# A change to a kernel

A Trainium2 kernel in Tile for eight cores. Each change is traced through the code before it is run; then its result is given, and at the end why.

## The inputs

From the reference program:

~~~python
D_MODEL = 2048
BATCH = 1
SEQ = 1024
DEPTH = 1
N_MIXERS = 4
MIX_WIDTH = D_MODEL
RMS_EPS = 1e-6
NEG_INF = -1e30
S5_GROUP = 16
S5_GROUPS = MIX_WIDTH // S5_GROUP
S5_STATE = 64
S5_DT_MIN = 1e-3
S5_DT_MAX = 1e-1
DIFF_HEADS = 16
DIFF_HEAD_DIM = MIX_WIDTH // (2 * DIFF_HEADS)
Q_BLOCK = 128
MOBA_HEADS = 16
MOBA_HEAD_DIM = MIX_WIDTH // MOBA_HEADS
MOBA_BLOCK = 256
MOBA_TOPK = 3
MOBA_Q_CHUNK = 16
SWA_Q_HEADS = 32
SWA_KV_HEADS = 4
SWA_HEAD_DIM = MIX_WIDTH // SWA_Q_HEADS
SWA_WINDOW = 128
kernel_name = 'hybrid_s5_diff_moba_swa_trunk'
_drawn_inputs = setup_float32
def setup_float32(seed: int = 0) -> dict:
    key = jax.random.key(0)
    ks = jax.random.split(key, 32)
    f32 = jnp.float32
    d, e = D_MODEL, MIX_WIDTH
    n_a, n_b, n_c, n_d = (_n_layers_of(0), _n_layers_of(1), _n_layers_of(2), _n_layers_of(3))
    g, p, c = S5_GROUPS, S5_STATE, S5_GROUP
    def nrm(k, shape, scale):
        return jax.random.normal(k, shape, f32) * scale
    swa_cols = SWA_Q_HEADS * SWA_HEAD_DIM + 2 * SWA_KV_HEADS * SWA_HEAD_DIM + e
    n_idx = jnp.arange(p, dtype=f32)
    return {
        'x': nrm(ks[0], (BATCH, SEQ, d), 1.0),
        'pre_norm': 1.0 + nrm(ks[1], (DEPTH, d), 0.02),
        'post_norm': 1.0 + nrm(ks[2], (DEPTH, d), 0.02),
        's5_w_in': nrm(ks[3], (n_a, d, 2 * e), d ** -0.5),
        's5_a_re': -0.5 + nrm(ks[4], (n_a, g, p), 0.01),
        's5_a_im': math.pi * n_idx + nrm(ks[5], (n_a, g, p), 0.01),
        's5_log_dt': jax.random.uniform(ks[6], (n_a, g), f32, math.log(S5_DT_MIN), math.log(S5_DT_MAX)),
        's5_b_re': nrm(ks[7], (n_a, g, p, c), (2 * c) ** -0.5),
        's5_b_im': nrm(ks[8], (n_a, g, p, c), (2 * c) ** -0.5),
        's5_c_re': nrm(ks[9], (n_a, g, c, p), 0.5),
        's5_c_im': nrm(ks[10], (n_a, g, c, p), 0.5),
        's5_d': nrm(ks[11], (n_a, e), 1.0),
        's5_w_glu': nrm(ks[12], (n_a, e, e), e ** -0.5),
        's5_b_glu': nrm(ks[13], (n_a, e), 0.01),
        's5_w_out': nrm(ks[14], (n_a, e, d), e ** -0.5),
        'diff_w_in': nrm(ks[15], (n_b, d, 4 * e), d ** -0.5),
        'diff_lq1': nrm(ks[16], (n_b, DIFF_HEAD_DIM), 0.1),
        'diff_lk1': nrm(ks[17], (n_b, DIFF_HEAD_DIM), 0.1),
        'diff_lq2': nrm(ks[18], (n_b, DIFF_HEAD_DIM), 0.1),
        'diff_lk2': nrm(ks[19], (n_b, DIFF_HEAD_DIM), 0.1),
        'diff_subln': 1.0 + nrm(ks[20], (n_b, 2 * DIFF_HEAD_DIM), 0.02),
        'diff_w_out': nrm(ks[21], (n_b, e, d), e ** -0.5),
        'moba_w_in': nrm(ks[22], (n_c, d, 4 * e), d ** -0.5),
        'moba_w_out': nrm(ks[23], (n_c, e, d), e ** -0.5),
        'swa_w_in': nrm(ks[24], (n_d, d, swa_cols), d ** -0.5),
        'swa_sinks': nrm(ks[25], (n_d, SWA_Q_HEADS), 0.5),
        'swa_w_out': nrm(ks[26], (n_d, e, d), e ** -0.5),
    }
def setup_float32(seed=0):
    import zlib
    import numpy as np
    out = dict(_drawn_inputs(seed))
    spreads = {}
    factors = {'post_norm': 3.904, 's5_a_re': 8.0, 's5_b_glu': 8.0}
    for name, (base, spread) in spreads.items():
        noise = np.random.default_rng([zlib.crc32(name.encode()), seed]).standard_normal(out[name].shape)
        drawn = base * np.exp(spread * noise) if base else spread * noise
        out[name] = jnp.asarray(drawn.astype(out[name].dtype))
    for name, factor in factors.items():
        out[name] = (out[name] * factor).astype(out[name].dtype)
    return out
def setup_inputs():
    return {k: jnp.asarray(v).astype(jnp.bfloat16) for k, v in setup_float32(0).items()}
~~~

## The kernel

This version passes the check below.

~~~python
import math
import ml_dtypes
import numpy as np
from concourse import bass, mybir
from concourse.libnrt import PhysicalAddress, get_dma_mask_from_physical, logical_to_physical_core_id
AF = mybir.ActivationFunctionType
OP = mybir.AluOpType
BF = mybir.dt.bfloat16
F32 = mybir.dt.float32
CORES = ("core_a", "core_b", "hbm")
GROUPS = [list(range(8))]
P = 128
EPS = 1e-6
MAGIC = 12582912.0
TWO_PI = 6.283185
N_LO = -7
PW = 258
PIECES = (1, 1, 2, 4, 4, 2, 2)
def input_shard_spec():
    return {
        "s5_a_re": (None, CORES, None),
        "s5_a_im": (None, CORES, None),
        "s5_log_dt": (None, CORES),
        "s5_b_re": (None, CORES, None, None),
        "s5_b_im": (None, CORES, None, None),
        "s5_c_re": (None, CORES, None, None),
        "s5_c_im": (None, CORES, None, None),
        "s5_d": (None, CORES),
        "s5_b_glu": (None, CORES),
        "post_norm": (None, CORES),
        "s5_w_glu": (None, None, CORES),
        "s5_w_out": (None, None, CORES),
    }
def _consts():
    i = np.arange(P)
    mask = (i[None, :] // 16 >= i[:, None] // 16).astype(np.float32)
    swap = np.zeros((P, P))
    swap[i, (i + 64) % P] = 1.0
    cb = np.concatenate([np.eye(P), mask, swap, np.ones((P, P))], axis=1).astype(ml_dtypes.bfloat16)
    sg = np.where(i < 64, 1.0, -1.0)[:, None]
    cf = np.concatenate(
        [
            np.tile(np.arange(P), (P, 1)),
            np.tile(np.arange(N_LO, N_LO + 16), (P, 1)),
            sg,
            -sg,
            TWO_PI * sg,
            np.full((P, 1), math.pi / 2),
            np.full((P, 1), EPS),
            np.full((P, 1), -0.5),
        ],
        axis=1,
    ).astype(np.float32)
    return cb, cf
def kernel(tc, ins, outs):
    nc = tc.nc
    with (
        tc.sbuf_pool(name="big", bufs=1) as big,
        tc.sbuf_pool(name="sm", bufs=1) as sm,
        tc.psum_pool(name="psum", bufs=1) as psum,
        tc.manual_schedule(),
    ):
        _body(tc, nc, ins, outs, big, sm, psum)
def _body(tc, nc, ins, outs, big, sm, psum):
    V, S, G, T, SY = nc.vector, nc.scalar, nc.gpsimd, nc.tensor, nc.sync
    def at(off, shape, dt, name):
        return big.tile(shape, dt, name=name, offset=off)
    def K(shape, dt, name, bufs=1):
        return sm.tile(shape, dt, name=name, tag=name, bufs=bufs)
    def ps(tag, bufs=1, dt=F32):
        return psum.tile([P, 512 if dt == F32 else 1024], dt, name=tag, tag=tag, bufs=bufs)
    def tt(out, a, b, op, eng=V):
        eng.tensor_tensor(out=out, in0=a, in1=b, op=op)
    def ts(out, a, s1, o0, s2=None, o1=OP.bypass, eng=V):
        if s2 is None:
            eng.tensor_scalar(out=out, in0=a, scalar1=s1, scalar2=None, op0=o0)
        else:
            eng.tensor_scalar(out=out, in0=a, scalar1=s1, scalar2=s2, op0=o0, op1=o1)
    def bc_in(ap, n):
        return ap.unsqueeze(2).to_broadcast([P, ap.shape[1], n])
    def bc_out(ap, n):
        return ap.unsqueeze(1).to_broadcast([P, n, ap.shape[1]])
    pid = SY.partition_id()
    cb_np, cf_np = _consts()
    cb_d = nc.inline_tensor(cb_np, name="cb")
    cf_d = nc.inline_tensor(cf_np, name="cf")
    w_u = at(0, [P, 16, 256], BF, "w_u")
    w_z = at(8192, [P, 16, 256], BF, "w_z")
    w_g = at(16384, [P, 16, 256], BF, "w_g")
    gT = at(24576, [P, 2, 1024], BF, "gT")
    sz = at(28672, [P, 2, 1024], BF, "sz")
    GA = 32768
    aw = at(GA, [P, 16, 128], F32, "aw")
    ar = at(GA + 8192, [P, 16, 128], F32, "ar")
    prod1 = at(GA + 16384, [P, 16, 128], BF, "prod1")
    prod2 = at(GA + 20480, [P, 16, 128], BF, "prod2")
    BtT = at(GA + 24576, [P, 16, 128], BF, "BtT")
    dD = at(GA + 28672, [P, 16, 128], BF, "dD")
    HA = 65536
    h_all, off = [], HA
    for i, n in enumerate(PIECES):
        w = n * 128 + (2 if i == len(PIECES) - 1 else 0)
        h_all.append(at(off, [P, 8, w], BF, f"h_all{i}"))
        off += 16 * w
    where = [(i, j) for i, n in enumerate(PIECES) for j in range(n)]
    SS = 99328
    x_own = at(SS, [P, 2048], BF, "x_own")
    h_mine = at(SS + 4096, [P, 2050], BF, "h_mine")
    UT = at(SS + 8256, [P, 16, 128], BF, "UT")
    COS = at(SS + 12352, [P, 16, 128], BF, "COS")
    SIN = at(SS + 16448, [P, 16, 128], BF, "SIN")
    ON = at(SS + 20544, [P, 16, 128], BF, "ON")
    O2 = at(SS + 24640, [P, 16, 128], BF, "O2")
    M0 = at(SS + 28736, [P, 16, 128], BF, "M0")
    Bt = at(SS + 32832, [P, 16, 192], BF, "Bt")
    rhoT = at(SS + 38976, [P, 16, 128], F32, "rhoT")
    SW = SS + 47168
    XR = 157056
    xo = XR + 16384
    names = ("wP", "rP", "eP", "sP", "cP", "Pr", "Pi", "BB1", "BB2", "bt1", "bt2")
    wP, rP, eP, sP, cP, Pr, Pi, BB1, BB2, bt1, bt2 = (
        at(xo + 1024 * i, [P, 16, 16], BF if n.startswith("BB") else F32, n) for i, n in enumerate(names)
    )
    BC = at(xo + 11264, [P, 512], BF, "BC")
    C1 = at(xo + 12288, [P, 16, 16], BF, "C1")
    C2 = at(xo + 12800, [P, 16, 16], BF, "C2")
    Er = at(XR, [P, 16, 15, 16], BF, "Er")
    Ei = at(XR + 7680, [P, 16, 15, 16], BF, "Ei")
    CC = at(xo + 14336, [P, 2, 128], BF, "CC")
    cb = K([P, 512], BF, "cb")
    cf = K([P, 150], F32, "cf")
    ident, mask, swap, ones = (cb[:, 128 * j : 128 * j + 128] for j in range(4))
    kio, nvec = cf[:, 0:128], cf[:, 128:144]
    sg, nsg, tpisg, halfpi, epsc, mhalf = (cf[:, 144 + j : 145 + j] for j in range(6))
    prmr = K([16, 5, 128], BF, "prmr")
    prm = K([P, 80], F32, "prm")
    dtb = K([P, 16], BF, "dtb")
    gain_o = K([P, 256], BF, "gain_o")
    zero = K([P, 512], BF, "zero")
    V.memset(zero[:], 0.0)
    S.dma_start(out=cb[:], in_=cb_d[:])
    S.dma_start(out=prmr[:, 2], in_=ins["pre_norm"][0].rearrange("(k p) -> k p", p=P))
    S.dma_start(
        out=prmr[:, 0].rearrange("g (h p) -> g h p", h=2),
        in_=ins["s5_a_re"][0].unsqueeze(1).to_broadcast([16, 2, 64]),
    )
    S.dma_start(
        out=prmr[:, 1].rearrange("g (h p) -> g h p", h=2),
        in_=ins["s5_a_im"][0].unsqueeze(1).to_broadcast([16, 2, 64]),
    )
    S.dma_start(out=dtb[:], in_=ins["s5_log_dt"][0:1, :].to_broadcast([P, 16]))
    G.dma_start(
        out=prmr[:, 3].rearrange("g (t c) -> g t c", t=8),
        in_=ins["s5_d"][0].rearrange("(g c) -> g c", c=16).unsqueeze(1).to_broadcast([16, 8, 16]),
    )
    G.dma_start(out=prmr[0:2, 4], in_=ins["s5_b_glu"][0].rearrange("(h p) -> h p", p=P))
    G.dma_start(out=cf[:], in_=cf_d[:])
    xk = ins["x"][0].rearrange("(k t) d -> k t d", t=8)
    for lo, hi in ((0, 512), (512, 1024), (1024, 2048)):
        SY.dma_start(
            out=x_own[:, lo:hi], in_=xk[:, bass.ds(pid, 1), lo:hi].rearrange("k o d -> k (o d)")
        )
    wiv = ins["s5_w_in"][0].rearrange("(k p) n -> p k n", p=P)
    def load_u(q):
        SY.dma_start(out=w_u[:, 4 * q : 4 * q + 4], in_=wiv[:, 4 * q : 4 * q + 4, bass.ds(pid * 256, 256)])
    def load_b():
        for lo, nm in ((0, "s5_b_re"), (64, "s5_b_im")):
            SY.dma_start(
                out=BC[lo : lo + 64, 0:256].rearrange("p (g c) -> p g c", g=16), in_=ins[nm][0].rearrange("g p c -> p g c")
            )
    def load_c():
        for lo, nm in ((0, "s5_c_re"), (64, "s5_c_im")):
            SY.dma_start(out=CC[:, :, lo : lo + 64], in_=ins[nm][0].rearrange("(h g) c p -> (g c) h p", h=2))
    load_u(0)
    def small(name, n=16):
        return K([P, n], F32, name)
    rho, v8, rA = small("rho"), small("v8"), small("rA", 8)
    lrdt, lrc, v, vr, tmp, mag1 = (small(n) for n in ("lrdt", "lrc", "v", "vr", "tmp", "mag1"))
    den, f1, f2, rden = (small(n) for n in ("den", "f1", "f2", "rden"))
    def prep_exponents():
        tt(lrdt[:], lr, dt[:], OP.mult)
        tt(v[:], li, dt[:], OP.mult)
        ts(lrc[:], lrdt[:], -10.0, OP.max)
        ts(v[:], v[:], 1.0 / (2 * math.pi), OP.mult)
        tt(eP[:], bc_in(lrc[:], 16), bc_out(nvec, 16), OP.mult)
        S.activation(eP[:], eP[:], AF.Exp)
        S.activation(mag1[:], lrdt[:], AF.Exp)
        S.activation(rho[:], lrc[:], AF.Exp, scale=8.0)
        ts(tmp[:], v[:], MAGIC, OP.add, MAGIC, OP.subtract)
        tt(den[:], lr, lr, OP.mult)
        tt(vr[:], v[:], tmp[:], OP.subtract)
        tt(f1[:], li, li, OP.mult)
        tt(wP[:], bc_in(vr[:], 16), bc_out(nvec, 16), OP.mult)
        ts(v8[:], vr[:], 8.0, OP.mult)
        ts(rP[:], wP[:], MAGIC, OP.add, MAGIC, OP.subtract)
        ts(tmp[:], v8[:], MAGIC, OP.add, MAGIC, OP.subtract)
        tt(rP[:], wP[:], rP[:], OP.subtract)
        S.activation(sP[:], rP[:], AF.Sin, scale=TWO_PI)
        S.activation(cP[:], rP[:], AF.Abs)
        S.activation(cP[:], cP[:], AF.Sin, scale=-TWO_PI, bias=halfpi)
        tt(v8[:], v8[:], tmp[:], OP.subtract)
        tt(den[:], den[:], f1[:], OP.add)
        ts(bglh[:], prm[:, 64:66], 0.5, OP.mult)
    def prep_powers():
        tt(aw[:], bc_in(v8[:], 128), bc_out(kio, 16), OP.mult, G)
        ts(ar[:], aw[:], MAGIC, OP.add, MAGIC, OP.subtract, G)
        tt(ar[:], aw[:], ar[:], OP.subtract, G)
        tt(dD[:], bc_out(ident, 16), bc_in(dcol, 128), OP.mult, G)
        G.tensor_copy(rhoT[:], bc_in(rho[:], 128))
        G.memset(rhoT[:, :, 127:128], 0.0)
        V.reciprocal(rden[:], den[:])
        tt(Pr[:], eP[:], cP[:], OP.mult)
        tt(Pi[:], eP[:], sP[:], OP.mult)
        for lo, hi in ((-N_LO, 8 - N_LO), (0, -N_LO)):
            for src, dst in ((Pr, Er), (Pi, Ei)):
                S.activation(dst[:, :, lo:hi], src[:, :, lo:hi].unsqueeze(3).to_broadcast([P, 16, hi - lo, 16]), AF.Copy)
        S.activation(aw[:], ar[:], AF.Abs)
        abr, abi, fr, fi, f3, f4 = (small(n) for n in ("abr", "abi", "fr", "fi", "f3", "f4"))
        tt(abr[:], mag1[:], cP[:, :, 1 - N_LO], OP.mult)
        tt(abi[:], mag1[:], sP[:, :, 1 - N_LO], OP.mult)
        ts(abr[:], abr[:], -1.0, OP.add)
        tt(f2[:], abi[:], li, OP.mult)
        tt(f1[:], abr[:], lr, OP.mult)
        tt(f3[:], abi[:], lr, OP.mult)
        tt(f4[:], abr[:], li, OP.mult)
        tt(fr[:], f1[:], f2[:], OP.add)
        tt(fi[:], f3[:], f4[:], OP.subtract)
        tt(fr[:], fr[:], rden[:], OP.mult)
        tt(fi[:], fi[:], rden[:], OP.mult)
        nsfr, nsfi, nfi = (small(n) for n in ("nsfr", "nsfi", "nfi"))
        ts(nsfr[:], fr[:], nsg, OP.mult)
        ts(nsfi[:], fi[:], nsg, OP.mult)
        ts(nfi[:], fi[:], -1.0, OP.mult)
        return fr, nsfr, nsfi, nfi
    def prep_c():
        pt = ps("tr", 2, BF)
        for hh in range(2):
            T.transpose(pt[:, 128 * hh : 128 * hh + 128], CC[:, hh, :], ident)
        V.tensor_copy(BC[:, 256:512], pt[:, 0:256])
    def prep_bb(fr, nsfr, nsfi, nfi):
        pt = ps("sc", 2)
        T.matmul(pt[:], lhsT=swap, rhs=BC[:], start=True, stop=True)
        g3 = lambda a: a.rearrange("p (g c) -> p g c", g=16)
        B1, B2 = g3(BC[:, 0:256]), g3(pt[:, 0:256])
        tt(bt1[:], bc_in(fr[:], 16), B1, OP.mult)
        tt(bt2[:], bc_in(nsfi[:], 16), B2, OP.mult)
        tt(BB1[:], bt1[:], bt2[:], OP.add)
        tt(bt1[:], bc_in(nfi[:], 16), B1, OP.mult)
        tt(bt2[:], bc_in(nsfr[:], 16), B2, OP.mult)
        tt(BB2[:], bt1[:], bt2[:], OP.add)
        ts(C1[:], g3(BC[:, 256:512]), sg, OP.mult)
        ts(C2[:], g3(pt[:, 256:512]), -1.0, OP.mult)
    def table(out, c1, c2, n0, step):
        i0 = n0 - N_LO
        sl = slice(i0, i0 + 8) if step > 0 else slice(i0, i0 - 8 if i0 - 8 >= 0 else None, -1)
        v4 = [p_[:].rearrange("p g (t c) -> p g t c", t=8) for p_ in (prod1, prod2)]
        for o_, e_, c_ in ((v4[0], Er, c1), (v4[1], Ei, c2)):
            tt(o_, e_[:, :, sl], c_[:].unsqueeze(2).to_broadcast([P, 16, 8, 16]), OP.mult)
        tt(out[:], prod1[:], prod2[:], OP.add)
    def prep_bt():
        for q in range(2):
            pt = ps("tr", 2, BF)
            for j in range(8):
                T.transpose(pt[:, 128 * j : 128 * j + 128], BtT[:, 8 * q + j], ident)
            ptv = pt[:].rearrange("p (g s) -> p g s", g=8)
            S.activation(Bt[:, 8 * q : 8 * q + 8, 64:192], ptv, AF.Copy)
            S.activation(Bt[:, 8 * q : 8 * q + 8, 0:64], ptv[:, :, 64:128], AF.Copy)
    def prep_rot():
        S.activation(COS[:], aw[:], AF.Sin, scale=-TWO_PI, bias=halfpi)
    def prep_rot2():
        S.activation(SIN[:], ar[:], AF.Sin, scale=tpisg)
    warm = ps("sc", 2)
    for _ in range(9):
        T.matmul(warm[:], lhsT=zero[:, 0:128], rhs=zero[:], start=True, stop=True)
    jk = K([P, 1], F32, "jk")
    S.activation(jk[:], zero[:, 0:1], AF.Exp)
    pp = ps("sc", 2, BF)
    for j, n in ((2, 16), (0, 16), (1, 16), (3, 16), (4, 2)):
        T.transpose(pp[:, 16 * j : 16 * j + n], prmr[0:n, j], ident[0:n, 0:n])
    V.tensor_copy(prm[:, 0:66], pp[:, 0:66])
    lr, li, gain_f, dcol = (prm[:, 16 * j : 16 * j + 16] for j in range(4))
    ssq = K([P, 2], F32, "ssq")
    ms = K([P, 1], F32, "ms")
    rst = K([P, 1], F32, "rst")
    dt = K([P, 16], F32, "dt")
    S.activation(dt[:], dtb[:], AF.Exp)
    bglh = K([P, 2], F32, "bglh")
    xt = {}
    for first, n, tag in ((0, 1, "acc0"), (1, 1, "acc1"), (2, 2, "acc2"), (4, 4, "acc3"), (8, 4, "tr"), (12, 4, "tr")):
        xt[first] = ps(tag, 2 if tag == "tr" else 1, BF)
        for j in range(n):
            T.transpose(
                xt[first][:, 128 * j : 128 * j + 128], x_own[:, 128 * (first + j) : 128 * (first + j) + 128], ident
            )
    def h_act(first, n):
        for j in range(n):
            k = first + j
            S.activation(
                h_mine[:, 128 * k : 128 * k + 128], xt[first][:, 128 * j : 128 * j + 128], AF.Copy,
                scale=gain_f[:, k : k + 1],
            )
    def h_dve(first, n):
        V.tensor_tensor(
            out=h_mine[:, 128 * first : 128 * (first + n)].rearrange("p (k c) -> p k c", k=n),
            in0=xt[first][:, 0 : 128 * n].rearrange("p (k c) -> p k c", k=n),
            in1=bc_in(gain_f[:, first : first + n], 128), op=OP.mult,
        )
    with tc.collective(replica_groups=GROUPS, shared_outs=[h[:] for h in h_all], sems=len(PIECES)) as cc:
        def send_h(i):
            k = sum(PIECES[:i])
            last = i == len(PIECES) - 1
            cc.remote_dma_broadcast_einops(
                h_all[i][:], h_mine[:, 128 * k : 128 * (k + PIECES[i]) + (2 if last else 0)],
                remote_sem=cc.sems[i], repeat="R p f -> S p R f",
            )
        h_act(0, 1)
        send_h(0)
        h_dve(1, 1)
        send_h(1)
        h_dve(2, 2)
        send_h(2)
        G.memset(CC[:, 0, 0:1], 0.0)
        G.memset(w_u[:, 4, 0:1], 0.0)
        load_c()
        load_u(1)
        h_act(4, 4)
        send_h(3)
        G.memset(BC[:, 0:1], 0.0)
        G.memset(w_u[:, 8, 0:1], 0.0)
        load_b()
        load_u(2)
        h_dve(8, 4)
        send_h(4)
        G.memset(w_u[:, 12, 0:1], 0.0)
        load_u(3)
        S.activation(gT[:, 0], x_own[:, 0:1024], AF.Square, accum_out=ssq[:, 0:1])
        h_act(12, 4)
        send_h(5)
        prep_exponents()
        V.tensor_tensor_reduce(
            out=gT[:, 1], in0=x_own[:, 1024:2048], in1=x_own[:, 1024:2048], scale=1.0,
            scalar=0.0, op0=OP.mult, op1=OP.add, accum_out=ssq[:, 1:2],
        )
        tt(ms[:], ssq[:, 0:1], ssq[:, 1:2], OP.add)
        ts(ms[:], ms[:], 1.0 / 2048, OP.mult, EPS, OP.add)
        G.tensor_tensor(out=rst[:], in0=ms[:], in1=mhalf, op=OP.pow)
        V.tensor_copy(h_mine[:, 2048:2049], rst[:])
        tt(h_mine[:, 2049:2050], rst[:], h_mine[:, 2048:2049], OP.subtract)
        send_h(6)
        G.memset(w_z[:, 0, 0:1], 0.0)
        for i in range(len(PIECES)):
            cc.wait_inc(cc.sems[i], 16, acquire=[h_all[i][:]])
    for q in range(2):
        SY.dma_start(
            out=w_z[:, 8 * q : 8 * q + 8], in_=wiv[:, 8 * q : 8 * q + 8, bass.ds(pid * 256 + 2048, 256)]
        )
    wgv = ins["s5_w_glu"][0].rearrange("(k p) n -> p k n", p=P)
    for q in range(2):
        SY.dma_start(out=w_g[:, 8 * q : 8 * q + 8], in_=wgv[:, 8 * q : 8 * q + 8])
    SY.dma_start(out=gain_o[:], in_=ins["post_norm"][0:1, :].to_broadcast([P, 256]))
    up = [ps(f"acc{i}") for i in range(4)]
    hooks = {}
    fs = []
    hooks[1] = lambda: (fs.extend(prep_powers()), prep_c())
    hooks[5] = lambda: (prep_bb(*fs), table(BtT, BB1, BB2, 7, -1), table(ON, C1, C2, -7, 1))
    hooks[12] = lambda: (prep_bt(), prep_rot())
    for k in range(16):
        i, j = where[k]
        for t in range(8):
            T.matmul(
                up[t // 2][:, 256 * (t % 2) : 256 * (t % 2) + 256],
                lhsT=h_all[i][:, t, 128 * j : 128 * j + 128],
                rhs=w_u[:, k], start=(k == 0 and t % 2 == 0), stop=(k == 15),
                skip_group_check=True,
            )
        if k in hooks:
            hooks[k]()
    w_o = at(0, [P, 16, 256], BF, "w_o")
    wov = ins["s5_w_out"][0].rearrange("(k p) n -> p k n", p=P)
    for q in range(2):
        SY.dma_start(out=w_o[:, 8 * q : 8 * q + 8], in_=wov[:, 8 * q : 8 * q + 8])
    xres = [None] * 8
    def load_x(t):
        xres[t] = at(XR + 4096 * t, [P, 2048], BF, f"xres{t}")
        SY.dma_start(out=xres[t][:], in_=xk[:, t])
    for t in range(4):
        load_x(t)
    pz = []
    def zmm():
        for i in range(4):
            ct, th = i // 2, i % 2
            pz.append(ps(f"acc{i}"))
            for k in range(16):
                pi_, j = where[k]
                T.matmul(
                    pz[i][:], lhsT=w_z[:, k, 128 * ct : 128 * ct + 128],
                    rhs=h_all[pi_][:, 4 * th : 4 * th + 4, 128 * j : 128 * j + 128],
                    start=(k == 0), stop=(k == 15),
                )
                yield
    zg = zmm()
    def zf(n):
        for _ in range(n):
            next(zg, None)
    Ub = at(SS, [P, 16, 8, 16], BF, "Ub")
    hl = h_all[-1]
    HR = 128 * PIECES[-1]
    tt(rA[:], hl[:, :, HR], hl[:, :, HR + 1], OP.add)
    for t in range(8):
        src = up[t // 2][:, 256 * (t % 2) : 256 * (t % 2) + 256].rearrange("p (g c) -> p g c", g=16)
        if t in (2, 3, 7):
            S.activation(Ub[:, :, t], src, AF.Copy, scale=rA[:, t : t + 1])
        else:
            ts(Ub[:, :, t], src, rA[:, t : t + 1], OP.mult)
    prep_rot2()
    dR = at(SS + 4096, [P, 8, 128], BF, "dR")
    tt(dR[:], bc_out(ident, 8), bc_in(hl[:, :, HR], 128), OP.mult, G)
    r_bc = K([P, 1024], BF, "r_bc")
    def v3(a):
        return a.rearrange("p (g c) -> p g c", g=4)
    SA, SB, Qs, V1, V2 = (
        [at(SW + 1056 * (2 * i + b), [P, 514], BF, f"{n}{b}") for b in range(2)]
        for i, n in enumerate(("SA", "SB", "Qs", "V1", "V2"))
    )
    for b in range(2):
        V.memset(Qs[b][:, 0:1], 0.0)
    pys = {}
    def ut(q):
        pt = ps("tr", 2, BF)
        for j in range(8):
            T.transpose(pt[:, 128 * j : 128 * j + 128], Ub[:, 8 * q + j].rearrange("p t c -> p (t c)"), ident)
        V.tensor_copy(UT[:, 8 * q : 8 * q + 8], pt[:].rearrange("p (g c) -> p g c", g=8))
    def o2_mm(q):
        pt = ps(f"acc{2 + q % 2}")
        T.matmul(pt[:], lhsT=swap, rhs=ON[:, 4 * q : 4 * q + 4], start=True, stop=True)
        S.activation(O2[:, 4 * q : 4 * q + 4], v3(pt[:]), AF.Copy)
    def s_mm(q):
        for dst, lo in ((SA, 64), (SB, 0)):
            pa = ps("sc", 2)
            for j in range(4):
                g = 4 * q + j
                T.matmul(
                    pa[:, 128 * j : 128 * j + 128], lhsT=Bt[:, g, lo : lo + 128], rhs=UT[:, g], start=True, stop=True
                )
            S.activation(dst[q % 2][:, 0:512], pa[:], AF.Copy)
    def m0_mm(q):
        gs = slice(4 * q, 4 * q + 4)
        pt = ps(f"acc{2 + q % 2}")
        T.matmul(pt[:], lhsT=ident, rhs=dD[:, gs], start=True, stop=False, skip_group_check=True)
        for j in range(4):
            T.matmul(
                pt[:, 128 * j : 128 * j + 128], lhsT=BtT[:, 4 * q + j], rhs=ON[:, 4 * q + j],
                start=False, stop=(j == 3), skip_group_check=True,
            )
        tt(M0[:, gs], v3(pt[:]), bc_out(mask, 4), OP.mult)
    def chain(q):
        gs = slice(4 * q, 4 * q + 4)
        b = q % 2
        t1, t2, qs = SA[b], SB[b], Qs[b]
        tt(v3(t1[:, 0:512]), v3(t1[:, 0:512]), COS[:, gs], OP.mult)
        tt(v3(t2[:, 0:512]), v3(t2[:, 0:512]), SIN[:, gs], OP.mult)
        tt(t1[:, 0:512], t1[:, 0:512], t2[:, 0:512], OP.add)
        V.tensor_tensor_scan(
            out=qs[:, 1:513], data0=t1[:, 0:512], data1=rhoT[:, gs].rearrange("p g c -> p (g c)"),
            initial=0.0, op0=OP.add, op1=OP.mult,
        )
        tt(v3(V1[b][:, 0:512]), v3(qs[:, 0:512]), COS[:, gs], OP.mult)
        tt(v3(V2[b][:, 0:512]), v3(qs[:, 0:512]), SIN[:, gs], OP.mult)
    def y_mm(q):
        b = q % 2
        py = ps("tr", 2)
        for j in range(4):
            g = 4 * q + j
            o = py[:, 128 * j : 128 * j + 128]
            T.matmul(o, lhsT=UT[:, g], rhs=M0[:, g], start=True, stop=False)
            T.matmul(o, lhsT=V1[b][:, 128 * j : 128 * j + 128], rhs=ON[:, g], start=False, stop=False)
            T.matmul(o, lhsT=V2[b][:, 128 * j : 128 * j + 128], rhs=O2[:, g], start=False, stop=True)
        S.activation(
            Yb[:, :, 64 * q : 64 * q + 64].rearrange("p t (g c) -> p g t c", g=4),
            py[:].rearrange("p (g t c) -> p g t c", g=4, t=8),
            AF.Gelu_apprx_tanh,
        )
    def gt_mm(cc, hf):
        pt = ps("tr", 2, BF)
        for t in range(8):
            T.transpose(pt[:, 128 * t : 128 * t + 128], Yb[:, t, 128 * hf : 128 * hf + 128], ident)
        V.tensor_copy(gT[:, hf, 0:512], pt[:, 0:512])
        S.activation(gT[:, hf, 512:1024], pt[:, 512:1024], AF.Copy)
        for th in range(2):
            cc.remote_dma_broadcast_einops(
                g_all[:, hf, th], gT[:, hf, 512 * th : 512 * th + 512],
                remote_sem=cc.sems[2 * hf + th], repeat="R p f -> S p R f",
            )
    zr, tz = {}, {}
    UTO = SS + 8256
    def z_scale(i):
        zr[i] = at(SS + 1024 * i, [P, 512], BF, f"zr{i}")
        tt(zr[i][:], pz[i][:], r_bc[:, 512 * (i % 2) : 512 * (i % 2) + 512], OP.mult)
    def z_tanh(i):
        tz[i] = at(UTO + 1024 * i, [P, 512], BF, f"tz{i}")
        S.activation(tz[i][:], zr[i][:], AF.Tanh, scale=0.5)
    def z_gate(i):
        ct, th = i // 2, i % 2
        s_ = sz[:, ct, 512 * th : 512 * th + 512]
        V.scalar_tensor_tensor(out=s_, in0=tz[i][:], scalar=1.0, in1=zr[i][:], op0=OP.add, op1=OP.mult)
        tt(s_, s_, gT[:, ct, 512 * th : 512 * th + 512], OP.mult)
    zf(6)
    m0_mm(0)
    ut(0)
    zf(2)
    m0_mm(1)
    s_mm(0)
    for q in range(4):
        o2_mm(q)
    S.activation(jk[:], zero[:, 0:1], AF.Gelu_apprx_tanh)
    chain(0)
    ut(1)
    s_mm(1)
    m0_mm(2)
    chain(1)
    for th in range(2):
        pt = ps(f"acc{2 + th}")
        T.matmul(pt[:], lhsT=ones, rhs=dR[:, 4 * th : 4 * th + 4], start=True, stop=True)
        S.activation(r_bc[:, 512 * th : 512 * th + 512], pt[:], AF.Copy)
    m0_mm(3)
    zf(4)
    Yb = at(SS + 4096, [P, 8, 256], BF, "Yb")
    y_mm(0)
    g_all = at(GA, [P, 2, 2, 8, 512], BF, "g_all")
    with tc.collective(replica_groups=GROUPS, shared_outs=[g_all[:]], sems=4) as cc:
        zf(4)
        s_mm(2)
        chain(2)
        zf(6)
        y_mm(1)
        zf(4)
        s_mm(3)
        gt_mm(cc, 0)
        chain(3)
        z_scale(0)
        zf(6)
        y_mm(2)
        zf(9)
        y_mm(3)
        S.activation(jk[:], zero[:, 0:1], AF.Tanh)
        zf(3)
        gt_mm(cc, 1)
        zf(64)
        for i in range(4):
            cc.wait_inc(cc.sems[i], 16, acquire=[g_all[:, i // 2, i % 2]])
    for i in range(1, 4):
        z_scale(i)
    for i in range(4):
        z_tanh(i)
    for i in range(4):
        z_gate(i)
    for t in range(4, 8):
        load_x(t)
    o_all = at(SS, [P, 8, 8, PW], BF, "o_all")
    G.memset(o_all[:].rearrange("p t r c -> p (t r c)").bitcast(F32), 0.0)
    y2_all = at(HA, [P, 4, 8, 2, 256], BF, "y2_all")
    y2 = at(8192, [P, 4, 2, 256], BF, "y2")
    tgs = [at(12288 + 1024 * b, [P, 2, 256], BF, f"tg{b}") for b in range(2)]
    with tc.collective(replica_groups=GROUPS, shared_outs=[y2_all[:]], sems=4) as cc:
        pg = [ps(f"acc{i}") for i in range(4)]
        def gate_mm(hf, qt):
            for ct in range(2):
                for r in range(8):
                    T.matmul(
                        pg[qt][:, 256 * ct : 256 * ct + 256],
                        lhsT=w_g[:, 2 * r + hf, 128 * ct : 128 * ct + 128],
                        rhs=g_all[:, hf, qt // 2, r, 256 * (qt % 2) : 256 * (qt % 2) + 256],
                        start=(hf == 0 and r == 0 and ct == 0), stop=(hf == 1 and r == 7),
                        skip_group_check=True,
                    )
        for qt in range(4):
            gate_mm(0, qt)
        for qt in range(4):
            gate_mm(1, qt)
            tg = tgs[qt % 2]
            for ct in range(2):
                S.activation(
                    tg[:, ct], pg[qt][:, 256 * ct : 256 * ct + 256], AF.Tanh, scale=0.5, bias=bglh[:, ct : ct + 1]
                )
            V.scalar_tensor_tensor(
                out=y2[:, qt], in0=tg[:], scalar=1.0, in1=sz[:, :, 256 * qt : 256 * qt + 256],
                op0=OP.add, op1=OP.mult,
            )
            cc.remote_dma_broadcast_einops(
                y2_all[:, qt], y2[:, qt], remote_sem=cc.sems[qt], repeat="R p h f -> S p R h f"
            )
        for qt in range(4):
            cc.wait_inc(cc.sems[qt], 16, acquire=[y2_all[:, qt]])
    piece = at(SS + 33024, [P, 8, PW], BF, "piece")
    fins = [at(SS + 37152 + 4096 * b, [P, 2048], BF, f"fin{b}") for b in range(3)]
    fts = [at(SS + 49440 + 2560 * b, [P, 1280], BF, f"ft{b}") for b in range(2)]
    sqs = [at(14336 + 512 * b, [P, 256], BF, f"sq{b}") for b in range(2)]
    sqf = small("sqf", 8)
    ov = outs[0][0].rearrange("(k t) d -> k t d", t=8)
    def out_mm(t):
        po = ps("sc", 2)
        for r in range(8):
            for ct in range(2):
                T.matmul(
                    po[:, 0:256],
                    lhsT=y2_all[:, t // 2, r, ct, 128 * (t % 2) : 128 * (t % 2) + 128],
                    rhs=w_o[:, 2 * r + ct],
                    start=(r == 0 and ct == 0), stop=(r == 7 and ct == 1),
                )
        S.activation(sqs[t % 2][:], po[:, 0:256], AF.Square, scale=0.25, accum_out=sqf[:, t : t + 1])
        V.scalar_tensor_tensor(
            out=piece[:, t, 0:256], in0=po[:, 0:256], scalar=0.25, in1=gain_o[:], op0=OP.mult, op1=OP.mult
        )
        S.activation(piece[:, t, 256:257], sqf[:, t : t + 1], AF.Copy)
        tt(piece[:, t, 257:258], sqf[:, t : t + 1], piece[:, t, 256:257], OP.subtract)
    def send(cc, t):
        for arm in tc.SwitchCoreId([mybir.EngineType.Pool], n=256):
            me = arm.logical % 8
            node = arm.node_id_4
            chip = arm.logical - me
            phys = [logical_to_physical_core_id(chip + r, node, trn_type="TRN2") for r in range(8)]
            to = PhysicalAddress.from_phys(phys[0], node_id=node)
            masks = [get_dma_mask_from_physical(ph, phys[0]) for ph in phys]
            cc.remote_dma(
                o_all[:, t, me], piece[:, t], remote_sem=cc.sems[t], pid=to.pnc, routing_id=to.rid,
                dma_engine_mask=masks[me],
            )
            if me == 0:
                cc.wait_inc(cc.sems[t], sum(m.bit_count() for m in masks), acquire=[o_all[:, t]])
    rss = {}
    def row_scale(t):
        ss, rss[t] = K([P, 1], F32, "ss", 2), K([P, 1], F32, "rs", 2)
        V.tensor_reduce(out=ss[:], in_=o_all[:, t, :, 256:258], axis=mybir.AxisListType.XY, op=OP.add)
        ts(ss[:], ss[:], 1.0 / 2048, OP.mult, EPS, OP.add)
        tt(rss[t][:], ss[:], mhalf, OP.pow, G)
    def combine(t, nv, ns, npool, cuts=1):
        f = fins[t % 3][:].rearrange("p (r c) -> p r c", r=8)
        xr = xres[t][:].rearrange("p (r c) -> p r c", r=8)
        w = 8 // cuts
        for c in range(cuts):
            r0 = w * c
            fv = fts[(t + c) % 2][:, 0 : 256 * (w - nv)].rearrange("p (r c) -> p r c", r=w - nv)
            a, b, e = r0 + nv, r0 + w - npool, r0 + w
            S.activation(fv, o_all[:, t, a:e, 0:256], AF.Copy, scale=rss[t][:])
            V.scalar_tensor_tensor(
                out=f[:, r0:a], in0=o_all[:, t, r0:a, 0:256], scalar=rss[t][:], in1=xr[:, r0:a],
                op0=OP.mult, op1=OP.add,
            )
            if npool:
                tt(f[:, b:e], fv[:, b - a : e - a], xr[:, b:e], OP.add, G)
            tt(f[:, a:b], fv[:, 0 : b - a], xr[:, a:b], OP.add)
            SY.dma_start(out=ov[:, t, 256 * r0 : 256 * e], in_=fins[t % 3][:, 256 * r0 : 256 * e])
    with tc.collective(replica_groups=GROUPS, shared_outs=[o_all[:]], sems=8) as cc:
        for t in range(8):
            out_mm(t)
            send(cc, t)
            if t >= 2:
                combine(t - 2, 3, 5, 2)
            if t >= 1:
                row_scale(t - 1)
        combine(6, 3, 5, 2)
        row_scale(7)
        combine(7, 2, 2, 0, cuts=2)
~~~

## The check

Each version is built for the chip and then run in the instruction-level simulator with its race detector on. The run must end, and the outputs must be finite and agree with the reference within bounds. A version can fail by a data race, a semaphore race, a deadlock, NaN or inf, wrong values, a read of memory that it has not written, or a refusal by the build. The simulator fills memory that was never written with NaN and refuses most reads of bytes that still belong to an earlier tile. Tile gives a tile its slot at its first write; tiles of one tag take their slots in the order in which the code first writes them, while other ready work may be reordered; a deadlock over slots is found when the kernel is built. The race detector takes semaphore waits and drains, with what follows from them, as order. Queue order serves between TensorE's matmuls and transposes, except in the row-tile case below; on another engine it does not order a compute instruction's write after an earlier compute instruction's read, whatever the distance. It also counts as data races, when nothing orders them, two engines on one PSUM bank and 32-partition quadrant, reads included; two matmuls from different row tiles of one tiling mode into one bank and quadrant; and two Pool instructions in which different Q7 cores both read or both write the same 16 partitions, the cores being counted from each operand's start partition. A wait on an engine's compute instruction covers its earlier compute instructions. Most reads of SBUF or PSUM bytes last written under another tensor's name are refused, padding included.

## Change 1, to the kernel above

~~~diff
--- before.py
+++ after.py
@@ -15,7 +15,7 @@
 TWO_PI = 6.283185
 N_LO = -7
 PW = 258
-PIECES = (1, 1, 2, 4, 4, 2, 2)
+PIECES = (1, 1, 2, 2, 2, 4, 2, 2)
 def input_shard_spec():
     return {
         "s5_a_re": (None, CORES, None),
@@ -172,6 +172,7 @@
         for lo, nm in ((0, "s5_c_re"), (64, "s5_c_im")):
             SY.dma_start(out=CC[:, :, lo : lo + 64], in_=ins[nm][0].rearrange("(h g) c p -> (g c) h p", h=2))
     load_u(0)
+    load_u(1)
     def small(name, n=16):
         return K([P, n], F32, name)
     rho, v8, rA = small("rho"), small("v8"), small("rA", 8)
@@ -202,19 +203,16 @@
         tt(den[:], den[:], f1[:], OP.add)
         ts(bglh[:], prm[:, 64:66], 0.5, OP.mult)
     def prep_powers():
-        tt(aw[:], bc_in(v8[:], 128), bc_out(kio, 16), OP.mult, G)
-        ts(ar[:], aw[:], MAGIC, OP.add, MAGIC, OP.subtract, G)
+        ts(ar[:], aw[:], MAGIC, OP.add, MAGIC, OP.subtract)
         tt(ar[:], aw[:], ar[:], OP.subtract, G)
         tt(dD[:], bc_out(ident, 16), bc_in(dcol, 128), OP.mult, G)
         G.tensor_copy(rhoT[:], bc_in(rho[:], 128))
         G.memset(rhoT[:, :, 127:128], 0.0)
-        V.reciprocal(rden[:], den[:])
-        tt(Pr[:], eP[:], cP[:], OP.mult)
-        tt(Pi[:], eP[:], sP[:], OP.mult)
         for lo, hi in ((-N_LO, 8 - N_LO), (0, -N_LO)):
             for src, dst in ((Pr, Er), (Pi, Ei)):
                 S.activation(dst[:, :, lo:hi], src[:, :, lo:hi].unsqueeze(3).to_broadcast([P, 16, hi - lo, 16]), AF.Copy)
         S.activation(aw[:], ar[:], AF.Abs)
+        S.activation(COS[:], aw[:], AF.Sin, scale=-TWO_PI, bias=halfpi)
         abr, abi, fr, fi, f3, f4 = (small(n) for n in ("abr", "abi", "fr", "fi", "f3", "f4"))
         tt(abr[:], mag1[:], cP[:, :, 1 - N_LO], OP.mult)
         tt(abi[:], mag1[:], sP[:, :, 1 - N_LO], OP.mult)
@@ -265,8 +263,6 @@
             ptv = pt[:].rearrange("p (g s) -> p g s", g=8)
             S.activation(Bt[:, 8 * q : 8 * q + 8, 64:192], ptv, AF.Copy)
             S.activation(Bt[:, 8 * q : 8 * q + 8, 0:64], ptv[:, :, 64:128], AF.Copy)
-    def prep_rot():
-        S.activation(COS[:], aw[:], AF.Sin, scale=-TWO_PI, bias=halfpi)
     def prep_rot2():
         S.activation(SIN[:], ar[:], AF.Sin, scale=tpisg)
     warm = ps("sc", 2)
@@ -319,24 +315,24 @@
         send_h(1)
         h_dve(2, 2)
         send_h(2)
-        G.memset(CC[:, 0, 0:1], 0.0)
-        G.memset(w_u[:, 4, 0:1], 0.0)
-        load_c()
-        load_u(1)
         h_act(4, 4)
         send_h(3)
+        send_h(4)
+        G.memset(CC[:, 0, 0:1], 0.0)
         G.memset(BC[:, 0:1], 0.0)
         G.memset(w_u[:, 8, 0:1], 0.0)
+        load_c()
+        load_u(2)
         load_b()
-        load_u(2)
         h_dve(8, 4)
-        send_h(4)
+        send_h(5)
         G.memset(w_u[:, 12, 0:1], 0.0)
         load_u(3)
         S.activation(gT[:, 0], x_own[:, 0:1024], AF.Square, accum_out=ssq[:, 0:1])
         h_act(12, 4)
-        send_h(5)
+        send_h(6)
         prep_exponents()
+        tt(aw[:], bc_in(v8[:], 128), bc_out(kio, 16), OP.mult, G)
         V.tensor_tensor_reduce(
             out=gT[:, 1], in0=x_own[:, 1024:2048], in1=x_own[:, 1024:2048], scale=1.0,
             scalar=0.0, op0=OP.mult, op1=OP.add, accum_out=ssq[:, 1:2],
@@ -344,9 +340,12 @@
         tt(ms[:], ssq[:, 0:1], ssq[:, 1:2], OP.add)
         ts(ms[:], ms[:], 1.0 / 2048, OP.mult, EPS, OP.add)
         G.tensor_tensor(out=rst[:], in0=ms[:], in1=mhalf, op=OP.pow)
+        V.reciprocal(rden[:], den[:])
+        tt(Pr[:], eP[:], cP[:], OP.mult)
+        tt(Pi[:], eP[:], sP[:], OP.mult)
         V.tensor_copy(h_mine[:, 2048:2049], rst[:])
         tt(h_mine[:, 2049:2050], rst[:], h_mine[:, 2048:2049], OP.subtract)
-        send_h(6)
+        send_h(7)
         G.memset(w_z[:, 0, 0:1], 0.0)
         for i in range(len(PIECES)):
             cc.wait_inc(cc.sems[i], 16, acquire=[h_all[i][:]])
@@ -361,9 +360,10 @@
     up = [ps(f"acc{i}") for i in range(4)]
     hooks = {}
     fs = []
-    hooks[1] = lambda: (fs.extend(prep_powers()), prep_c())
-    hooks[5] = lambda: (prep_bb(*fs), table(BtT, BB1, BB2, 7, -1), table(ON, C1, C2, -7, 1))
-    hooks[12] = lambda: (prep_bt(), prep_rot())
+    hooks[1] = lambda: fs.extend(prep_powers())
+    hooks[5] = prep_c
+    hooks[7] = lambda: (prep_bb(*fs), table(BtT, BB1, BB2, 7, -1), table(ON, C1, C2, -7, 1))
+    hooks[14] = prep_bt
     for k in range(16):
         i, j = where[k]
         for t in range(8):
@@ -492,12 +492,11 @@
                 remote_sem=cc.sems[2 * hf + th], repeat="R p f -> S p R f",
             )
     zr, tz = {}, {}
-    UTO = SS + 8256
     def z_scale(i):
-        zr[i] = at(SS + 1024 * i, [P, 512], BF, f"zr{i}")
+        zr[i] = at(SS + 38976 + 1024 * i, [P, 512], BF, f"zr{i}")
         tt(zr[i][:], pz[i][:], r_bc[:, 512 * (i % 2) : 512 * (i % 2) + 512], OP.mult)
     def z_tanh(i):
-        tz[i] = at(UTO + 1024 * i, [P, 512], BF, f"tz{i}")
+        tz[i] = at(SS + 43072 + 1024 * i, [P, 512], BF, f"tz{i}")
         S.activation(tz[i][:], zr[i][:], AF.Tanh, scale=0.5)
     def z_gate(i):
         ct, th = i // 2, i % 2
@@ -508,38 +507,37 @@
     m0_mm(0)
     ut(0)
     zf(2)
+    s_mm(0)
+    ut(1)
     m0_mm(1)
-    s_mm(0)
+    zf(2)
+    s_mm(1)
     for q in range(4):
         o2_mm(q)
     S.activation(jk[:], zero[:, 0:1], AF.Gelu_apprx_tanh)
     chain(0)
-    ut(1)
-    s_mm(1)
-    m0_mm(2)
-    chain(1)
-    for th in range(2):
-        pt = ps(f"acc{2 + th}")
-        T.matmul(pt[:], lhsT=ones, rhs=dR[:, 4 * th : 4 * th + 4], start=True, stop=True)
-        S.activation(r_bc[:, 512 * th : 512 * th + 512], pt[:], AF.Copy)
-    m0_mm(3)
     zf(4)
     Yb = at(SS + 4096, [P, 8, 256], BF, "Yb")
     y_mm(0)
+    chain(1)
+    s_mm(2)
+    m0_mm(2)
+    zf(8)
+    y_mm(1)
     g_all = at(GA, [P, 2, 2, 8, 512], BF, "g_all")
     with tc.collective(replica_groups=GROUPS, shared_outs=[g_all[:]], sems=4) as cc:
-        zf(4)
-        s_mm(2)
         chain(2)
-        zf(6)
-        y_mm(1)
-        zf(4)
+        m0_mm(3)
         s_mm(3)
+        for th in range(2):
+            pt = ps(f"acc{2 + th}")
+            T.matmul(pt[:], lhsT=ones, rhs=dR[:, 4 * th : 4 * th + 4], start=True, stop=True)
+            S.activation(r_bc[:, 512 * th : 512 * th + 512], pt[:], AF.Copy)
         gt_mm(cc, 0)
         chain(3)
+        zf(4)
+        y_mm(2)
         z_scale(0)
-        zf(6)
-        y_mm(2)
         zf(9)
         y_mm(3)
         S.activation(jk[:], zero[:, 0:1], AF.Tanh)
@@ -548,6 +546,8 @@
         zf(64)
         for i in range(4):
             cc.wait_inc(cc.sems[i], 16, acquire=[g_all[:, i // 2, i % 2]])
+    o_all = at(SS, [P, 8, 8, PW], BF, "o_all")
+    G.memset(o_all[:].rearrange("p t r c -> p (t r c)").bitcast(F32), 0.0)
     for i in range(1, 4):
         z_scale(i)
     for i in range(4):
@@ -556,12 +556,16 @@
         z_gate(i)
     for t in range(4, 8):
         load_x(t)
-    o_all = at(SS, [P, 8, 8, PW], BF, "o_all")
-    G.memset(o_all[:].rearrange("p t r c -> p (t r c)").bitcast(F32), 0.0)
+    piece = at(SS + 33024, [P, 8, PW], BF, "piece")
+    fins = [at(SS + 37152 + 4096 * b, [P, 2048], BF, f"fin{b}") for b in range(3)]
+    fts = [at(SS + 49440 + 2560 * b, [P, 1280], BF, f"ft{b}") for b in range(2)]
+    sqs = [at(14336 + 512 * b, [P, 256], BF, f"sq{b}") for b in range(2)]
+    sqf = small("sqf", 8)
+    ov = outs[0][0].rearrange("(k t) d -> k t d", t=8)
     y2_all = at(HA, [P, 4, 8, 2, 256], BF, "y2_all")
     y2 = at(8192, [P, 4, 2, 256], BF, "y2")
     tgs = [at(12288 + 1024 * b, [P, 2, 256], BF, f"tg{b}") for b in range(2)]
-    with tc.collective(replica_groups=GROUPS, shared_outs=[y2_all[:]], sems=4) as cc:
+    with tc.collective(replica_groups=GROUPS, shared_outs=[y2_all[:], o_all[:]], sems=12) as cc:
         pg = [ps(f"acc{i}") for i in range(4)]
         def gate_mm(hf, qt):
             for ct in range(2):
@@ -591,73 +595,73 @@
             )
         for qt in range(4):
             cc.wait_inc(cc.sems[qt], 16, acquire=[y2_all[:, qt]])
-    piece = at(SS + 33024, [P, 8, PW], BF, "piece")
-    fins = [at(SS + 37152 + 4096 * b, [P, 2048], BF, f"fin{b}") for b in range(3)]
-    fts = [at(SS + 49440 + 2560 * b, [P, 1280], BF, f"ft{b}") for b in range(2)]
-    sqs = [at(14336 + 512 * b, [P, 256], BF, f"sq{b}") for b in range(2)]
-    sqf = small("sqf", 8)
-    ov = outs[0][0].rearrange("(k t) d -> k t d", t=8)
-    def out_mm(t):
-        po = ps("sc", 2)
-        for r in range(8):
-            for ct in range(2):
-                T.matmul(
-                    po[:, 0:256],
-                    lhsT=y2_all[:, t // 2, r, ct, 128 * (t % 2) : 128 * (t % 2) + 128],
-                    rhs=w_o[:, 2 * r + ct],
-                    start=(r == 0 and ct == 0), stop=(r == 7 and ct == 1),
+        def out_mm(t):
+            po = ps("sc", 2)
+            for r in range(8):
+                for ct in range(2):
+                    T.matmul(
+                        po[:, 0:256],
+                        lhsT=y2_all[:, t // 2, r, ct, 128 * (t % 2) : 128 * (t % 2) + 128],
+                        rhs=w_o[:, 2 * r + ct],
+                        start=(r == 0 and ct == 0), stop=(r == 7 and ct == 1),
+                    )
+            S.activation(sqs[t % 2][:], po[:, 0:256], AF.Square, scale=0.25, accum_out=sqf[:, t : t + 1])
+            V.scalar_tensor_tensor(
+                out=piece[:, t, 0:256], in0=po[:, 0:256], scalar=0.25, in1=gain_o[:], op0=OP.mult, op1=OP.mult
+            )
+            S.activation(piece[:, t, 256:257], sqf[:, t : t + 1], AF.Copy)
+            tt(piece[:, t, 257:258], sqf[:, t : t + 1], piece[:, t, 256:257], OP.subtract)
+        def send(cc, t):
+            for arm in tc.SwitchCoreId([mybir.EngineType.Pool], n=256):
+                me = arm.logical % 8
+                node = arm.node_id_4
+                chip = arm.logical - me
+                phys = [logical_to_physical_core_id(chip + r, node, trn_type="TRN2") for r in range(8)]
+                to = PhysicalAddress.from_phys(phys[0], node_id=node)
+                masks = [get_dma_mask_from_physical(ph, phys[0]) for ph in phys]
+                cc.remote_dma(
+                    o_all[:, t, me], piece[:, t], remote_sem=cc.sems[4 + t], pid=to.pnc, routing_id=to.rid,
+                    dma_engine_mask=masks[me],
                 )
-        S.activation(sqs[t % 2][:], po[:, 0:256], AF.Square, scale=0.25, accum_out=sqf[:, t : t + 1])
-        V.scalar_tensor_tensor(
-            out=piece[:, t, 0:256], in0=po[:, 0:256], scalar=0.25, in1=gain_o[:], op0=OP.mult, op1=OP.mult
-        )
-        S.activation(piece[:, t, 256:257], sqf[:, t : t + 1], AF.Copy)
-        tt(piece[:, t, 257:258], sqf[:, t : t + 1], piece[:, t, 256:257], OP.subtract)
-    def send(cc, t):
-        for arm in tc.SwitchCoreId([mybir.EngineType.Pool], n=256):
-            me = arm.logical % 8
-            node = arm.node_id_4
-            chip = arm.logical - me
-            phys = [logical_to_physical_core_id(chip + r, node, trn_type="TRN2") for r in range(8)]
-            to = PhysicalAddress.from_phys(phys[0], node_id=node)
-            masks = [get_dma_mask_from_physical(ph, phys[0]) for ph in phys]
-            cc.remote_dma(
-                o_all[:, t, me], piece[:, t], remote_sem=cc.sems[t], pid=to.pnc, routing_id=to.rid,
-                dma_engine_mask=masks[me],
-            )
-            if me == 0:
-                cc.wait_inc(cc.sems[t], sum(m.bit_count() for m in masks), acquire=[o_all[:, t]])
-    rss = {}
-    def row_scale(t):
-        ss, rss[t] = K([P, 1], F32, "ss", 2), K([P, 1], F32, "rs", 2)
-        V.tensor_reduce(out=ss[:], in_=o_all[:, t, :, 256:258], axis=mybir.AxisListType.XY, op=OP.add)
-        ts(ss[:], ss[:], 1.0 / 2048, OP.mult, EPS, OP.add)
-        tt(rss[t][:], ss[:], mhalf, OP.pow, G)
-    def combine(t, nv, ns, npool, cuts=1):
-        f = fins[t % 3][:].rearrange("p (r c) -> p r c", r=8)
-        xr = xres[t][:].rearrange("p (r c) -> p r c", r=8)
-        w = 8 // cuts
-        for c in range(cuts):
-            r0 = w * c
-            fv = fts[(t + c) % 2][:, 0 : 256 * (w - nv)].rearrange("p (r c) -> p r c", r=w - nv)
-            a, b, e = r0 + nv, r0 + w - npool, r0 + w
-            S.activation(fv, o_all[:, t, a:e, 0:256], AF.Copy, scale=rss[t][:])
+                if me == 0:
+                    cc.wait_inc(cc.sems[4 + t], sum(m.bit_count() for m in masks), acquire=[o_all[:, t]])
+        rss, fvs = {}, {}
+        def row_scale(t):
+            ss, rss[t] = K([P, 1], F32, "ss", 2), K([P, 1], F32, "rs", 2)
+            V.tensor_reduce(out=ss[:], in_=o_all[:, t, :, 256:258], axis=mybir.AxisListType.XY, op=OP.add)
+            ts(ss[:], ss[:], 1.0 / 2048, OP.mult, EPS, OP.add)
+            tt(rss[t][:], ss[:], mhalf, OP.pow, G)
+        def views(t):
+            f = fins[t % 3][:].rearrange("p (r c) -> p r c", r=8)
+            return f, xres[t][:].rearrange("p (r c) -> p r c", r=8)
+        def scaled(t, r0, a, e):
+            f, xr = views(t)
+            n = e - a
+            fvs[t, r0] = fts[(t + (r0 > 0)) % 2][:, 0 : 256 * n].rearrange("p (r c) -> p r c", r=n)
+            S.activation(fvs[t, r0], o_all[:, t, a:e, 0:256], AF.Copy, scale=rss[t][:])
             V.scalar_tensor_tensor(
                 out=f[:, r0:a], in0=o_all[:, t, r0:a, 0:256], scalar=rss[t][:], in1=xr[:, r0:a],
                 op0=OP.mult, op1=OP.add,
             )
-            if npool:
+        def finish(t, r0, a, b, e):
+            f, xr = views(t)
+            fv = fvs[t, r0]
+            if e > b:
                 tt(f[:, b:e], fv[:, b - a : e - a], xr[:, b:e], OP.add, G)
             tt(f[:, a:b], fv[:, 0 : b - a], xr[:, a:b], OP.add)
             SY.dma_start(out=ov[:, t, 256 * r0 : 256 * e], in_=fins[t % 3][:, 256 * r0 : 256 * e])
-    with tc.collective(replica_groups=GROUPS, shared_outs=[o_all[:]], sems=8) as cc:
         for t in range(8):
             out_mm(t)
             send(cc, t)
             if t >= 2:
-                combine(t - 2, 3, 5, 2)
+                scaled(t - 2, 0, 3, 8)
             if t >= 1:
                 row_scale(t - 1)
-        combine(6, 3, 5, 2)
+            if t >= 2:
+                finish(t - 2, 0, 3, 6, 8)
+        scaled(6, 0, 4, 8)
         row_scale(7)
-        combine(7, 2, 2, 0, cuts=2)
+        finish(6, 0, 4, 8, 8)
+        for r0 in (0, 4):
+            scaled(7, r0, r0 + 2, r0 + 4)
+            finish(7, r0, r0 + 2, r0 + 4, r0 + 4)
~~~

### Trace

1. The diff in order.
- PIECES becomes 8 entries; h_all tiles, sems and `where` follow.
- `load_u(1)` moves to the front without its memset.
- The first `ar` op goes to V; the `aw` product, rden, Pr and Pi move into the first collective; COS moves into prep_powers and prep_rot goes.
- Sends are renumbered 0..7; CC, BC and w_u loads are reordered.
- Hooks are now at 1, 5, 7 and 14.
- zr and tz move to SS+38976 and SS+43072.
- The s_mm, m0_mm, chain, y_mm and r_bc order changes; m0_mm(3) and the r_bc matmuls (acc2, acc3) move into the g_all collective.
- The o_all memset moves up; the last two collectives merge with 12 sems; combine splits into scaled and finish.

2. PIECES. The sum 1+1+2+2+2+4+2+2 is 16. The bytes are 16·(2048+2)=32800, so 65536+32800=98336, below SS=99328. `h_act(4,4)` fills k=4..7, and sends 3 and 4 carry 4-5 and 6-7. Send 5 carries 8-11, 6 carries 12-13, and 7 carries 14-15 plus the two rstd columns, issued after both columns are written. Waits run over `range(len(PIECES))`, eight of them. HR is 256 with the last piece 2. These agree.

3. Loads. w_u[:,4:8] has one writer now, the early `load_u(1)`, and the matmuls read it at k=4..7. `load_c` and `load_b` follow G's memsets of CC and BC under the same names. Quarters 2 and 3 load as before.

4. Is every operand of the moved preparation written? `aw` reads v8 after prep_exponents' last `tt(v8...)`; Pr and Pi read eP, cP and sP, and rden reads den, all from prep_exponents. `ar` on V reads aw, then G subtracts; COS reads aw after `S.activation(aw[:], ar[:], AF.Abs)`. COS has its own bytes, SS+12352..16448. Operands are SBUF, F32 or BF, legal for V, S and G. `prep_c` at k=5 fills BC[256:512] before `prep_bb` at k=7; tables come before `prep_bt` at k=14. Closed.

5. acc2 and acc3 under zmm. pz[2] takes acc2 at trip 33. The counts are 6, 8, 10, 14 (before y_mm(0)), 22 (before y_mm(1)), 26 (before y_mm(2)), then zf(9) gives 35. The last m0_mm and r_bc uses of acc2 and acc3 stand at count 22, so no cycle comes from there. pz[0] is complete at trip 16, before z_scale(0).

6. Double buffers of the scan. s_mm(2) rewrites SA[0] after chain(0); s_mm(3) rewrites SA[1] after chain(1). chain(2) rewrites V1[0] after y_mm(0), chain(3) rewrites V1[1] after y_mm(1). m0_mm(q) precedes y_mm(q), and ut(1) precedes s_mm(2). In order.

7. r_bc moved behind y_mm(0): what lies under dR? `dR = at(SS + 4096, [P, 8, 128], BF, "dR")` takes SS+4096..6144. `Yb = at(SS + 4096, [P, 8, 256], BF, "Yb")` takes SS+4096..8192. Before the change, the matmul `rhs=dR[:, 4 * th : 4 * th + 4]` came before `y_mm(0)`. Now y_mm(0) and y_mm(1) write Yb first, and dR is read later, inside the collective. Row t of Yb is 512 bytes, so y_mm(0) writes bytes 0..128 of each row, and rows 0..3 lie on dR. The two lifetimes cross.

8. What follows from the crossing? Yb gets its bytes at its first write, the Gelu on S in y_mm(0). Those bytes are free only when dR is released, and a tile's release depends on all its accessors, the r_bc matmuls included. Under `tc.manual_schedule()` those matmuls come after y_mm(0) in written order. On the queues, PE must first pass s_mm(2) and s_mm(3), whose two-slot "sc" tiles are emptied by S copies; those copies stand behind the blocked Gelu. S waits on dR's last reader, and that reader waits on S: a cycle over a slot. If the placement did not wait for dR, the matmul would instead read bytes last written as Yb, which is refused.

9. The same question for g_all. It spans GA..GA+32768, over BtT (GA+24576) and dD (GA+28672). `tc.collective(... shared_outs=[g_all[:]] ...)` now opens before m0_mm(3), which reads `dD[:, gs]` and `BtT[:, 4 * q + j]` inside the block. Previously m0_mm(3) stood ahead of it. Granting g_all to peers needs BtT and dD finished, while their reader follows: a second crossing of the same kind. How the entry claims the bytes is not printed.

10. zr and tz. zr0..3 take SS+38976..43072 and tz SS+43072..47168, exactly rhoT's 8192 bytes. rhoT's last reader is chain(3)'s scan, ahead of z_scale(0). o_all ends at SS+33024, clear of zr; the memset comes after the gt_mm reads of Yb and the UT, ON, O2 and M0 reads. Nothing found.

11. Tail. piece starts at SS+33024; fin0 and fin1 overlay zr and tz after z_gate. Sems 4+t run 4..11 of 12. scaled(6,0,4,8) makes a 4-row view, and finish with a=4, b=e=8 uses rows 0..4. For t=7 the two cuts use fts[1] and fts[0], two rows each. rss has two slots: row_scale(t-1) follows scaled(t-2), which follows row_scale(t-2). Sound.

12. Weighing. Steps 7-8 hold on every schedule; step 9 adds a later crossing of the same kind. Because a tile's bytes pass on only after all its accessors, and the old tile's reader is written after the new tile's writer and in turn waits for work queued on S behind that write, the forecast is a deadlock found at the build. The refusal of a read is the less likely form.

Verdict before the run: it deadlocks (chance of passing: 3 in 100).

### Result

The version deadlocked.

~~~text
concourse.bass_interp.DeadlockException: Deadlock detected!
Tile Yb_652 (needed by I-666, InstActivation from kernel.py::478) is waiting for a slot of tag 'offset=103424 bytes=4096 bufs=1 align_bytes=32' of pool 'big' (bufs=1); live tiles on the bytes of that tag's free slots: dR_545.
Tile sc_731 (needed by I-732, InstMatmult from kernel.py::442) is waiting for a slot of tag 'sc' (without tag= or offset=, a tile's tag is its name) of pool 'psum' (bufs=2); all of that tag's slots are held by sc_673, sc_679.
If the tiles on a line above must be live at the same time, raise bufs= for their tag or give some of them another tag.
If tiles on the same bytes must be live at the same time, give one of them other bytes, for example with offset= or a larger ring window.
Core 0, ins I-678, InstActivation from kernel.py::445 deadlocked waiting for instruction I-666, InstActivation from kernel.py::478 to start in instruction I-678
Core 0, ins I-684, InstActivation from kernel.py::445 deadlocked waiting for instruction I-678, InstActivation from kernel.py::445 to start in instruction I-684
Core 0, ins I-714, InstActivation from kernel.py::478 deadlocked waiting for instruction I-684, InstActivation from kernel.py::445 to start in instruction I-714
Core 0, ins I-718, InstTensorTensor from kernel.py::73 deadlocked waiting for instruction I-678, InstActivation from kernel.py::445 to complete in instruction I-718
Core 0, ins I-719, InstTensorTensor from kernel.py::73 deadlocked waiting for instruction I-684, InstActivation from kernel.py::445 to complete in instruction I-719
Core 0, ins I-719, InstTensorTensor from kernel.py::73 deadlocked waiting for instruction I-718, InstTensorTensor from kernel.py::73 to start in instruction I-719
Core 0, ins I-720, InstTensorTensor from kernel.py::73 deadlocked waiting for instruction I-718, InstTensorTensor from kernel.py::73 to complete in instruction I-720
Core 0, ins I-720, InstTensorTensor from kernel.py::73 deadlocked waiting for 
~~~

## Trying a fix

Steps 7 and 8 found it: offset 103424 is SS + 4096, where `Yb_652` waits at I-666 for `dR_545`, and `sc_731` at I-732 waits behind `sc_673` and `sc_679`. Moving dR keeps the late r_bc. Step 9's crossing is mended by placing `m0_mm(3)` before g_all.

~~~diff
--- before.py
+++ after.py
@@ -414,5 +414,5 @@
             ts(Ub[:, :, t], src, rA[:, t : t + 1], OP.mult)
     prep_rot2()
-    dR = at(SS + 4096, [P, 8, 128], BF, "dR")
+    dR = at(xo, [P, 8, 128], BF, "dR")
     tt(dR[:], bc_out(ident, 8), bc_in(hl[:, :, HR], 128), OP.mult, G)
     r_bc = K([P, 1024], BF, "r_bc")
@@ -525,8 +525,8 @@
     zf(8)
     y_mm(1)
+    m0_mm(3)
     g_all = at(GA, [P, 2, 2, 8, 512], BF, "g_all")
     with tc.collective(replica_groups=GROUPS, shared_outs=[g_all[:]], sems=4) as cc:
         chain(2)
-        m0_mm(3)
         s_mm(3)
         for th in range(2):
~~~

dR takes 2048 bytes at xo, exactly those of wP and rP, last read in prep_exponents; xres[4] takes them only after the r_bc matmuls. Yb then meets no live dR, and BtT and dD are finished before g_all. m0_mm(3) still finds acc3 free at count 22. The merged collective with 12 semaphores and the early memset of o_all are untested, so a hidden fault there is the main risk. Chance of passing: 82 in 100.

The patched version passed the check.

The pass confirms that `dR` at `xo` ends the deadlock; the patched version was not run on a chip. The late r_bc matmuls stay. `xres[4]` now also waits for them. "Step 9's crossing is mended" is false: that crossing was not a fault, since `m0_mm(3)`, on PE and V, waits for nothing queued behind the claim of g_all. Its move was not tested alone and gives up its place inside the collective.

## Why change 1 failed

The rule comes from the check and from Tile: a tile gets its slot at its first write, and the bytes below it pass on only after all accessors of the earlier tile. Before change 1 the two r_bc matmuls, which read `rhs=dR[:, 4 * th : 4 * th + 4]`, stood before `y_mm(0)`, so dR was finished when Yb needed its bytes. After it, the Gelu I-666, Yb's first write, waits on S for those matmuls; on PE they stand behind `sc_731`, whose slot is freed only by the copies I-678 and I-684, queued on S behind that Gelu.

On a chip. The build stops while the instructions are being ordered, so no program exists and nothing reaches a chip.

The trace in hindsight. The forecast was right. Steps 7 and 8 decided it.

Step 9 is false in "a second crossing of the same kind", and step 12 repeats it. In the failing version `m0_mm(3)`, on PE and V, waits for nothing queued behind the claim of g_all, so g_all can wait for dD and BtT without holding up their reader. Step 9 rested on a guess, as its own last line says. The patched version moves `m0_mm(3)` ahead of the block, so its pass alone does not settle this point; the order in the code does.

The pass agrees with what steps 5, 6 and 11 conclude.

To carry over. When a read is moved later past the first write of another tile placed with at() on overlapping bytes, check whether the old tile's last reader still stands before that write. If it does not, the write waits for that reader; follow the engine queues and two-slot PSUM tags between them, for under `tc.manual_schedule()` it is a deadlock when the reader in turn waits for something queued behind the write.
